# A change to a kernel

A Trainium2 kernel in Tile. Each change is traced through the code before it is run; then its result is given, and at the end why.

## The inputs

From the reference program:

~~~python
D_MODEL = 1024
BATCH = 1
SEQ = 1024
DEPTH = 1
CHUNK = 64
MLSTM_HEADS = 8
MLSTM_HEAD_DIM = D_MODEL // MLSTM_HEADS
MLSTM_WIDTH = MLSTM_HEADS * MLSTM_HEAD_DIM
MLSTM_CONV = 4
GATE_SOFT_CAP = 15.0
HGRN_HEADS = 8
HGRN_EXPAND = D_MODEL // HGRN_HEADS
HGRN_HEAD_DIM = D_MODEL // HGRN_HEADS
HGRN_KEY_WIDTH = HGRN_HEADS * HGRN_EXPAND
HGRN_WIDTH = HGRN_HEADS * HGRN_HEAD_DIM
HGRN_BLOCK = 16
D_FF = 2816
FFN_CONV = 3
RMS_EPS = 1e-6
NEG_BIG = -1e30
PROJ_COLS = (2 * MLSTM_WIDTH, MLSTM_WIDTH, MLSTM_WIDTH, MLSTM_HEADS, MLSTM_HEADS,
             HGRN_KEY_WIDTH, HGRN_KEY_WIDTH, HGRN_WIDTH, HGRN_WIDTH, D_MODEL, D_MODEL)
PROJ_WIDTH = sum(PROJ_COLS)
OFF_MLSTM_F = 4 * MLSTM_WIDTH + MLSTM_HEADS
kernel_name = 'hybrid_mlstm_hgrn2_convffn_adaln'
_first_inputs = setup_inputs
_narrow_inputs = setup_inputs
~~~

The reference program's inputs, by name, type and shape:

~~~text
x: float32 [1, 1024, 1024]
c: float32 [1, 1024]
ada_w: float32 [1, 1024, 6144]
ada_b: float32 [1, 6144]
mix_norm_w: float32 [1, 1024]
in_w: float32 [1, 1024, 10256]
in_b: float32 [1, 10256]
mlstm_conv_w: float32 [1, 4, 2048]
mlstm_conv_b: float32 [1, 2048]
mlstm_norm_w: float32 [1, 1024]
hgrn_lower_bounds: float32 [1, 1024]
hgrn_norm_w: float32 [1, 1024]
out_w: float32 [1, 1024, 1024]
ffn_norm_w: float32 [1, 1024]
ffn_up_w: float32 [1, 1024, 5632]
ffn_conv_w: float32 [1, 3, 5632]
ffn_conv_b: float32 [1, 5632]
ffn_down_w: float32 [1, 2816, 1024]
final_norm_w: float32 [1024]
~~~

## The kernel

This version passes the check below. Parts that the changes do not touch are left out, as marked.

~~~python
import heapq
from contextlib import ExitStack
import concourse.bass as bass
import concourse.tile as tile
from concourse import mybir
from concourse._compat import with_exitstack
F32 = mybir.dt.float32
F32R = mybir.dt.float32r
U8 = mybir.dt.uint8
AF = mybir.ActivationFunctionType
OP = mybir.AluOpType
P = 128
D = 1024
S = 1024
NT = S // P
KD = D // P
NH = 8
DFF = 2816
NF = DFF // P
EPS = 1e-6
CAP = 15.0
NEG = -1e30
OFF_Q, OFF_K, OFF_V, OFF_O, OFF_I = 0, 1024, 2048, 3072, 4096
OFF_HQ, OFF_HF, OFF_HV, OFF_HG, OFF_GA, OFF_GB = 4112, 5136, 6160, 7184, 8208, 9232
PW = 10256
RING = 4
RAW = 4
NJ = NF // 2
WIDE = 1056
MPACE = 3
APACE = 12
FPACE = 5
HPACE = 4
HLEAD = 6
FR0 = 1
AT1 = 5
AT = 6
LO = 4
DN0 = 150
DNPACE = 90
FR = 14
DEFER = 6
H2 = (1, 4, 5, 3)
PAIRS = (0, 4, 1, 2, 5, 3, 6, 7)
KSCALE = float(P) ** -0.5
def bcast_row(ap, off, n):
    return bass.AP(tensor=ap.tensor, offset=ap.offset + off, ap=[[0, P], [1, n]])
def rows_of(ap, off, n):
    return bass.AP(tensor=ap.tensor, offset=ap.offset + off, ap=[[P, n], [1, P]])
@with_exitstack
def trunk(ctx, tc, x, c, ada_w, ada_b, mix_norm_w, in_w, in_b, mlstm_conv_w, mlstm_conv_b,
# ... lines 52 to 54 left out
    PE, ACT, DVE, POOL, SP = nc.tensor, nc.scalar, nc.vector, nc.gpsimd, nc.sync
    PSUM = bass.MemoryType.PSUM
    ctx.enter_context(tc.manual_schedule())
    consts = ctx.enter_context(tc.tile_pool(name="consts", bufs=1))
    hpool = ctx.enter_context(tc.tile_pool(name="hpool", bufs=1))
    wpool = ctx.enter_context(tc.tile_pool(name="wpool", bufs=RING))
    small = ctx.enter_context(tc.tile_pool(name="small", bufs=2))
    vso = ctx.enter_context(tc.tile_pool(name="vso", bufs=1))
    vv = ctx.enter_context(tc.tile_pool(name="vv", bufs=1))
    mm = ctx.enter_context(tc.tile_pool(name="mm", bufs=4, space=PSUM))
    sd = ctx.enter_context(tc.tile_pool(name="sd", bufs=4, space=PSUM))
    mix = ExitStack()
    gt = mix.enter_context(tc.tile_pool(name="gt", bufs=1, side="right"))
    ev = mix.enter_context(tc.tile_pool(name="ev", bufs=2, side="right"))
    pw = mix.enter_context(tc.tile_pool(name="pw", bufs=1, side="right"))
# ... lines 70 to 77 left out
    def mm_bank():
        return mm.tile([P, 512], F32, name="mmb")
    def sd_bank():
        return sd.tile([P, 512], F32, name="sdb")
    clock = {"slot": 0, "seq": 0}
    tasks = []
    def spawn(gen, delay=0):
        clock["seq"] += 1
        heapq.heappush(tasks, (clock["slot"] + delay, clock["seq"], gen))
    def step():
        due, _, gen = heapq.heappop(tasks)
        clock["slot"] = max(clock["slot"], due)
        w = next(gen, None)
        if w is not None:
            spawn(gen, w)
    def tick():
        clock["slot"] += 1
        while tasks and tasks[0][0] <= clock["slot"]:
            step()
    def force(cond):
        while not cond():
            step()
    def later(delay, fn, *a):
        def g():
            fn(*a)
            return
            yield
        spawn(g(), delay)
    def run(gen):
        for _ in gen:
            tick()
    ident = consts.tile([P, P], F32, name="ident")
    ones = consts.tile([P, P], F32, name="ones")
    nhalf = consts.tile([P, 32], F32, name="nhalf")
    negm = gt.tile([P, P], F32, name="negm")
    lmask = gt.tile([P, 64 + 3 * 192], U8, name="lmask")
    POOL.memset(ident, 0.0)
    POOL.affine_select(out=ident, in_=ident, compare_op=OP.not_equal, fill=1.0, base=0,
                       pattern=[[-1, P]], channel_multiplier=1)
    POOL.memset(ones, 1.0)
    POOL.memset(nhalf, -0.5)
    def load_rows(q, r, parts):
        o = 0
        for ap, off, k in parts:
            q.dma_start(out=r[o:o + k, :], in_=rows_of(ap, off, k))
            o += k
        return o
    def rows_to_cols(dst, r, n):
        ps = sd_bank()
        PE.transpose(ps[:, :n], r[:n, :], ident[:n, :n])
        DVE.tensor_copy(dst, ps[:, :n])
    def rstd_into(dst, ms, scale):
        n = dst.shape[-1]
        DVE.tensor_scalar(dst, ms, scale, EPS, op0=OP.mult, op1=OP.add)
        POOL.tensor_tensor(out=dst, in0=dst, in1=nhalf[:, :n], op=OP.pow)
    hi_T = hpool.tile([P, KD, S], F32R, name="hiT")
    lo_T = hpool.tile([P, KD, S], F32R, name="loT")
    class Stream:
        def __init__(self):
            self.items, self.raw, self.parts = [], {}, {}
            self.nload = self.nsplit = 0
            self.wpos = []
        def add(self, srcs, k, n, ready=None):
            self.items.append((srcs, k, n, ready))
            self.wpos.append(len(self.items) - 1)
            return len(self.wpos) - 1
        def load(self):
            i = self.nload
            self.nload += 1
            srcs, k, n, ready = self.items[i]
            if ready is not None:
                force(ready)
            t = wpool.tile([P, WIDE], F32, name="wraw", bufs=RAW)
            v = t[:, :k * n].rearrange("p (k n) -> p k n", k=k)
            for lo, ln, src in srcs:
                SP.dma_start(out=v[:, :, lo:lo + ln], in_=src)
            self.raw[i] = t
        def split(self):
            self.split_hi()()
        def split_hi(self):
# ... lines 158 to 163 left out
            hi = wpool.tile([P, WIDE], F32R, name="whi")
            lo = wpool.tile([P, WIDE], F32R, name="wlo")
# ... lines 166 to 168 left out
            def split_lo(eng=DVE):
                eng.tensor_tensor(out=lo[:, :k * n], in0=t, in1=hi[:, :k * n].bitcast(F32),
                                  op=OP.subtract)
            return split_lo
        def ahead(self, w):
            w = min(w + RING, len(self.wpos) - 1)
            last = self.wpos[w]
            while self.nsplit <= last:
                self.split()
            while self.nload < min(last + 1 + RAW, len(self.items)):
                self.load()
        def after(self, w, delay):
            n = min(w + RING, len(self.wpos) - 1)
            if delay and self.items[self.wpos[n]][1] == KD:
                later(delay, self.ahead, w)
            else:
                self.ahead(w)
        def get(self, w):
            if self.wpos[w] not in self.parts:
                self.ahead(w - RING)
            return self.parts[self.wpos[w]]
    st = Stream()
    def col_src(wm, col, n):
        return wm.rearrange("(k p) n -> p k n", p=P)[:, :, col:col + n]
    def tok_items(wm, col, extra=None):
        r = []
        for j in range(4):
            srcs = [(0, 512, col_src(wm, col, 512)[:, 2 * j:2 * j + 2, :])]
            n = 512
            if extra is not None:
                srcs.append((512, 16, col_src(wm, extra, 16)[:, 2 * j:2 * j + 2, :]))
                n = 528
            r.append(st.add(srcs, 2, n))
        return r
    def feat_item(wm, col):
        return st.add([(0, P, col_src(wm, col, P))], KD, P)
# ... lines 205 to 227 left out
    def feat_half(item, half):
        whi, wlo = st.get(item)
        ps = mm_bank()
        hs = slice(half * 512, half * 512 + 512)
        for k in range(KD):
            for w, a in ((whi, hi_T), (whi, lo_T), (wlo, hi_T)):
                PE.matmul(ps, lhsT=w[:, k, :], rhs=a[:, k, hs],
                          start=(k == 0 and w is whi and a is hi_T),
                          stop=(k == KD - 1 and w is wlo))
            if k < KD - 1:
                yield
        return ps
    def feat_block(item, evac):
        for half in range(2):
            ps = yield from feat_half(item, half)
            if half == 1:
                st.ahead(item)
            evac(half, ps)
            yield
    plan = {}
    modc = consts.tile([P, 16], F32, name="modc")
    cs = consts.tile([P, KD], F32, name="csil")
    def ada_rest():
        def load(i):
            blk, q = divmod(i, 4)
            t = ev.tile([P, 2, 256], F32, name="araw")
            SP.dma_start(out=t, in_=col_src(adaw, 2 * D + blk * 256, 256)[:, 2 * q:2 * q + 2, :])
            return t
        nxt = load(0)
        for blk in range(16):
            a = ev.tile([P, 256], F32, name="adaacc", bufs=1)
# ... lines 259 to 284 left out
    def dn_combine():
        for j in range(NJ):
            r = pw.tile([P, 2, D], F32, name="dnr")
# ... lines 288 to 300 left out
    def combine(eng, o, x, y, op=OP.subtract):
        eng.tensor_tensor(out=o, in0=x, in1=y, op=op)
    def plan_heads(kind, hs):
        for h in hs:
            a, b = (OFF_Q, OFF_K) if kind == "A" else (OFF_HQ, OFF_HF)
            plan[kind, h, 0] = feat_item(inw, a + h * P)
            plan[kind, h, 1] = feat_item(inw, b + h * P)
# ... lines 308 to 320 left out
    bcols = consts.tile([P, 120], F32, name="bcols")
    fcols = consts.tile([P, 176], F32, name="fcols")
    fnc = consts.tile([P, 24], F32, name="fnc")
    cb3 = consts.tile([P, 16], F32, name="cb3")
    lb = consts.tile([P, KD], F32, name="lb")
    olb = consts.tile([P, KD], F32, name="olb")
    nolb = consts.tile([P, KD], F32, name="nolb")
    gmix = consts.tile([P, KD], F32, name="gmix")
    smix = consts.tile([P, 16], F32, name="smix")
    gff = consts.tile([P, KD], F32, name="gff")
    sff = consts.tile([P, KD], F32, name="sff")
    def transposed(src, hf):
        ps = sd_bank()
        for j in range(4):
            PE.transpose(ps[:, j * P:(j + 1) * P], src[:, (hf * 4 + j) * P:(hf * 4 + j + 1) * P], ident)
        return ps.rearrange("p (j t) -> p j t", j=4)
# ... lines 337 to 349 left out
    def modulate_lo(t, d, hfs=(0, 1)):
        ts = slice(t * P, (t + 1) * P)
        for hf in hfs:
            ks = slice(hf * 4, hf * 4 + 4)
            DVE.tensor_tensor(out=lo_T[:, ks, ts], in0=d[:, ks, :], in1=hi_T[:, ks, ts].bitcast(F32),
                              op=OP.subtract)
    def bias_tile(off, extra=None):
        b = ev.tile([P, 528], F32, name="bias")
        ACT.dma_start(out=b[:, :512], in_=bcast_row(in_b, off, 512))
        if extra is not None:
            ACT.dma_start(out=b[:, 512:528], in_=bcast_row(in_b, extra, 16))
        return b
    gpre = gt.tile([P, NT, 16], F32, name="gpre")
    li = gt.tile([P, NT, 8], F32, name="li")
    as_ = gt.tile([P, NT, 8], F32, name="as")
    gs = gt.tile([P, NT, 8], F32, name="gs")
    ebl = gt.tile([P, NT, 8], F32, name="ebl")
    def v_evac(v, bias, first):
        def f(t, ps):
            b3 = bias[:, :512].rearrange("p (h d) -> p h d", h=4)
            if not first:
                DVE.tensor_add(v[:, t, :, 0:P], ps[0].rearrange("p (h d) -> p h d", h=4), b3)
                return
            DVE.tensor_add(v[:, t, 0:2, 0:P], ps[0][:, :256].rearrange("p (h d) -> p h d", h=2),
                           b3[:, 0:2])
            DVE.tensor_add(v[:, t, 2, 0:8], ps[0][:, 256:264], bias[:, 256:264])
            DVE.tensor_add(v[:, t, 2, 8:P], ps[1][:, 0:120], bias[:, 264:384])
            DVE.tensor_add(v[:, t, 3, 0:P], ps[1][:, 120:248], bias[:, 384:512])
            DVE.tensor_add(gpre[:, t, :], ps[1][:, 248:264], bias[:, 512:528])
        return f
    def small_columns():
        r = ev.tile([P, 512], F32, name="ev", bufs=3)
# ... lines 382 to 393 left out
        le = small.tile([P, 32], F32, name="lbt")
# ... lines 395 to 403 left out
        POOL.affine_select(out=negm, in_=negm, compare_op=OP.is_ge, fill=NEG, base=0,
                           pattern=[[1, P]], channel_multiplier=-1)
        yield 4
        def between(v, src, step, dims, lo, width):
            POOL.affine_select(out=v, in_=src, compare_op=OP.is_ge, fill=0.0, base=-lo,
                               pattern=[[-step, dims[0]]] + dims[1], channel_multiplier=1)
            POOL.affine_select(out=v, in_=v, compare_op=OP.is_ge, fill=0.0, base=lo + width - 1,
                               pattern=[[step, dims[0]]] + [[-a, n] for a, n in dims[1]],
                               channel_multiplier=-1)
        mf = ev.tile([P, 512], F32, name="ev", bufs=3)
# ... lines 414 to 416 left out
        for i, m in enumerate((2, 8, 32)):
            yield 2
            nb = P // (4 * m)
            mf = ev.tile([P, 512], F32, name="ev", bufs=3)
# ... lines 421 to 433 left out
        POOL.affine_select(out=triu, in_=ones, compare_op=OP.is_ge, fill=0.0, base=0,
                           pattern=[[1, P]], channel_multiplier=-1)
# ... lines 436 to 438 left out
        DVE.tensor_scalar(u, e, 1.0, None, op0=OP.add)
        ACT.activation(lf, u, AF.Ln)
        DVE.scalar_tensor_tensor(w, u, 1.0, e, op0=OP.subtract, op1=OP.subtract)
# ... lines 442 to 464 left out
    def xload(sp, t, q):
        xt = sp.tile([P, D], F32, name="xt0", bufs=4)
        q.dma_start(out=xt, in_=x2d[t * P:(t + 1) * P, :])
        return xt
    def xsquare(xt, junk):
        s = small.tile([P, 2], F32, name="xss", bufs=4)
        ACT.activation(junk, xt, AF.Square, accum_out=s[:, 0:1])
        return s
    def xT_tile(sp):
        return sp.tile([P, KD, P], F32, name="xT", bufs=3)
    def xscale(xt, s):
        rstd_into(s[:, 1:2], s[:, 0:1], 1.0 / D)
        DVE.tensor_scalar(xt, xt, s[:, 1:2], None, op0=OP.mult)
    with tc.tile_pool(name="start", bufs=1) as sp:
        r0 = sp.tile([P, P], F32, name="r0")
        r1 = sp.tile([P, P], F32, name="r1")
        p1 = sp.tile([P, 32], F32, name="p1")
# ... lines 482 to 484 left out
        big = [vp.tile([P, 2, 2048], F32, name=n) for vp, n in ((vso, "so"), (vv, "v"))]
        slot = lambda k: big[k // 2 % 2][:, k % 2, :]
        acc = sp.tile([P, 2048], F32, name="ada0")
        def ada_load(k):
            SP.dma_start(out=slot(k), in_=adaw[k * P:(k + 1) * P, 0:2048])
# ... lines 490 to 493 left out
        csg = sp.tile([P, KD], F32, name="csg")
# ... lines 495 to 497 left out
        def x_front(t):
            d = xT_tile(sp)
            xscale(xts[t], xsquare(xts[t], d.rearrange("p k t -> p (k t)")))
            dts.append(d)
            pvs.append([transposed(xts[t], hf) for hf in range(2)])
        def ada_cols(q):
            for f in range(4 * q, 4 * q + 4):
                PE.matmul(pms[q % 2][:, f:f + 1], lhsT=acc[:, f * P:(f + 1) * P], rhs=ones[:, 0:1],
                          start=True, stop=True)
# ... lines 507 to 528 left out
        def mix_cols(i):
            ks, fs = slice(i * 4, i * 4 + 4), slice(8 + i * 4, 12 + i * 4)
            DVE.tensor_add(smix[:, ks], pms[i][:, ks], p1[:, 8 + i * 4:12 + i * 4])
            DVE.tensor_add(smix[:, fs], pms[i][:, fs], p1[:, 16 + i * 4:20 + i * 4])
            DVE.scalar_tensor_tensor(gmix[:, ks], smix[:, fs], 1.0, p1[:, ks], op0=OP.add, op1=OP.mult)
        mod0 = lambda i: modulate(0, dts[0], gmix, smix, pvs[0], (DVE, ACT), (i,))
        mix_cols(0)
        mod0(0)
# ... lines 537 to 546 left out
        def late_x(t):
            front = max(FR0, 8 * t - FR)
            at = max(AT1, 8 * t - AT)
            pre = 0 if t < 5 else 8 * t - 34
            yield pre
            xt = xts[t] if t < 4 else xload(sp, t, ACT)
            yield front - pre
            if t > 1:
                xscale(xt, xsquare(xt, acc[:, t % 2 * D:t % 2 * D + D]))
# ... lines 556 to 563 left out
        v_first = vv.tile([P, NT, 4, 129], F32, name="v")
# ... lines 565 to 570 left out
        run(tok_block(plan["A", "v", 0], v_evac(v_first, b1, True), 528,
                      before=lambda t: force(lambda: t in done_x)))
    hds = ExitStack()
    hd = hds.enter_context(tc.tile_pool(name="hd", bufs=1))
    def hdt(shape, tag, dt=F32):
        return hd.tile(shape, dt, name=tag, bufs=2 if tag in ("q", "k") else 1)
    bq = lambda j: bcols[:, j:j + 1]
    convw = lambda tap, j: bcols[:, 48 + tap * 16 + j:49 + tap * 16 + j]
    def conv_head(j, scale, dst):
        pre = hdt([P, 1028], "pre")
        POOL.memset(pre[:, 0:3], 0.0)
        acc = hdt([P, 1028], "acc")
        def work(half):
            hs = slice(half * 512, half * 512 + 512)
            o = half * 512
            for tap in range(3):
                DVE.scalar_tensor_tensor(acc[:, hs], pre[:, o + tap:o + tap + 512], convw(tap, j),
                                         acc[:, hs], op0=OP.mult, op1=OP.add)
                if tap < 2:
                    yield 1
            ACT.activation(dst[:, hs], acc[:, hs], AF.Sigmoid)
            yield 2
            DVE.scalar_tensor_tensor(dst[:, hs], acc[:, hs], scale, dst[:, hs], op0=OP.mult, op1=OP.mult)
        def f(half, ps):
            o = half * 512
            ACT.activation(pre[:, 3 + o:515 + o], ps, AF.Identity, bias=bq(j))
            ACT.activation(acc[:, o:o + 512], ps, AF.Identity, bias=cb3[:, j:j + 1], scale=convw(3, j))
            spawn(work(half), 1)
        return f
    CG = ((0, 1, 2), (3, 4, 5), (6, 7))
    side_done = set()
    def out_mult(so, inited, hl, c0, n, src):
        i = 0
# ... lines 604 to 615 left out
    def mlstm_side(key, prev, hl, h, qx, k, R, prev_fin, inited, ss, den, a):
        while (prev is not None and prev not in side_done) or not (prev_fin is None or prev_fin):
            yield 1
        row = hdt([P, NT, P], "row")
# ... lines 620 to 625 left out
        POOL.tensor_tensor(out=row, in0=row, in1=negm.unsqueeze(1).to_broadcast([P, NT, P]), op=OP.add)
        yield 4
        POOL.tensor_tensor(out=qt, in0=qt, in1=q, op=OP.mult)
# ... lines 629 to 649 left out
        C = k[:, 0:7 * 129].rearrange("p (t d) -> p t d", t=7)
# ... lines 651 to 663 left out
        for cg in CG:
# ... lines 665 to 670 left out
            n = len(cg)
            pv = ps[:, :n * 129].rearrange("p (t d) -> p t d", t=n)
            for i, cc in enumerate(cg):
                ACT.activation(kt[:, cc, :], pv[:, i, 0:P], AF.Square, accum_out=ss[:, hl, cc:cc + 1])
            DVE.tensor_copy(den[:, hl, cg[0]:cg[0] + n], pv[:, :, P])
            out_mult(so, inited, hl, cg[0], n, pv[:, :, 0:P])
            yield MPACE
        head_scale(a[:, hl, :], ss[:, hl, :], den[:, hl, :])
        side_done.add(key)
    def hq_evac(h, qx):
        def f(half, ps):
            d = qx.rearrange("p (t x) -> p t x", t=NT)[:, half * 4:half * 4 + 4, 0:P]
            pv = ps.rearrange("p (t x) -> p t x", t=4)
            ACT.activation(d, pv, AF.Sigmoid, bias=bq(16 + h))
            DVE.scalar_tensor_tensor(d, pv, bq(16 + h), d, op0=OP.add, op1=OP.mult)
        return f
    def hf_evac(h, dst):
        def f(half, ps):
            o = slice(half * 512, half * 512 + 512)
            ACT.activation(dst[:, o], ps, AF.Sigmoid, bias=bq(24 + h))
        return f
    def hgrn_side(key, prev, hl, h, qx, f, R, prev_fin, inited, ss, a):
        yield 1
        while (prev is not None and prev not in side_done) or not (prev_fin is None or prev_fin):
            yield 1
        X = qx.rearrange("p (t x) -> p t x", t=NT)
        Y, Q = X[:, :, 0:P], X[:, :, P:2 * P]
        K = hdt([P, S], "pre")
        f3 = f.rearrange("p (t x) -> p t x", t=NT)
        odd = lambda z: z.rearrange("p t (b two) -> p t b two", two=2)[:, :, :, 1]
        for hf in range(2):
            r = slice(hf * 512, hf * 512 + 512)
# ... lines 703 to 707 left out
        T = hdt([P, S], "row")
# ... lines 709 to 718 left out
        def scores(hf, cols):
            for b in range(2 * hf, 2 * hf + 2):
                ps = sd_bank()
                for i in range(2):
                    cc = 2 * b + i
                    PE.matmul(ps[:, i * 192:i * 192 + 192], lhsT=K[:, cc * P:(cc + 1) * P],
                              rhs=cols(cc), start=True, stop=True)
                yield sc[:, 2 * b:2 * b + 2, :], ps[:, :384].rearrange("p (t x) -> p t x", t=2)
        def select(o, mk, d):
            while len(mk.shape) < len(d.shape):
                mk = mk.unsqueeze(1)
            DVE.copy_predicated(o, mk.to_broadcast(list(d.shape)), d)
        def mul(o, x, y, e=DVE):
            e.tensor_tensor(out=o, in0=x, in1=y, op=OP.mult)
        halves = (slice(0, NT // 2), slice(NT // 2, NT))
        pair = lambda z: z.rearrange("p (t b two) -> p t b two", t=NT, two=2)
        f4, K2 = pair(f), pair(K)
        Y2, Q2 = (z.rearrange("p t (b two) -> p t b two", two=2) for z in (Y, Q))
        t2 = tot[1].rearrange("p (t b) -> p t b", t=NT)
        lanes = []
        for m, lv in ((2, 1), (8, 3), (32, 5)):
            nb = P // (4 * m)
            blocks = lambda z: z.rearrange("p t (b q j) -> p t b q j", q=4, j=m)
            lanes.append((m, nb, tot[lv].rearrange("p (t b q) -> p t b q", t=NT, q=4),
                          tot[lv + 1].rearrange("p (t b q) -> p t b q", t=NT, q=2), blocks(Q), blocks(Y),
                          K.rearrange("p (t b q j) -> p t b q j", t=NT, q=4, j=m),
                          X.rearrange("p t (y b x) -> p t y b x", y=2, x=4 * m)[:, :, :, :, m:]))
        def widen(gi, h):
            m, nb, Tm, T2, Q4, Y4, K4, cols = lanes[gi]
            bc = lambda z: z.unsqueeze(3).to_broadcast([P, NT // 2, nb, m])
            mul(Y4[:, h, :, 1], Q4[:, h, :, 3], bc(Tm[:, h, :, 2]))
            mul(Y4[:, h, :, 2], Q4[:, h, :, 2], bc(Tm[:, h, :, 1]))
            mul(Y4[:, h, :, 3], Y4[:, h, :, 1], bc(Tm[:, h, :, 1]))
        for hf, h in enumerate(halves):
            for o, d in scores(hf, lambda cc: X[:, cc, 0:192]):
                DVE.tensor_mul(o, d[:, :, 0:P], ident.unsqueeze(1).to_broadcast([P, 2, P]))
                select(odd(o), lmask[:, 0:64], d[:, :, P:192])
# ... lines 756 to 760 left out
        for gi, (m, nb, Tm, T2, Q4, Y4, K4, cols) in enumerate(lanes):
            bc = lambda z: z.unsqueeze(3).to_broadcast([P, NT // 2, nb, m])
            mo = 64 + gi * 192
            mk = lmask[:, mo:mo + 96].rearrange("p (b x) -> p b x", b=nb)
# ... lines 765 to 768 left out
            for hf, h in enumerate(halves):
                for o, d in scores(hf, lambda cc: cols[:, cc]):
                    ov = o.rearrange("p t (b x) -> p t b x", b=nb)
                    dy = d[:, :, 0:96].rearrange("p t (b x) -> p t b x", b=nb)
# ... lines 773 to 796 left out
        C = f[:, 0:7 * P].rearrange("p (t d) -> p t d", t=7)
# ... lines 798 to 813 left out
        for b in range(2):
            ps = sd_bank()
            for i in range(4):
# ... lines 817 to 819 left out
                if cc:
                    PE.matmul(o, lhsT=Q[:, cc, :], rhs=C[:, cc - 1, :], start=False, stop=True)
            pv = ps.rearrange("p (t d) -> p t d", t=4)
            for i in range(4):
                cc = 4 * b + i
                ACT.activation(kt[:, cc, :], pv[:, i, :], AF.Square, accum_out=ss[:, hl, cc:cc + 1])
            out_mult(so, inited, hl, 4 * b, 4, pv)
            yield 3
        head_scale(a[:, hl, :], ss[:, hl, :], None)
        side_done.add(key)
    def gate_evac(so, inited, bias, silu):
        def f(t, ps):
            e = ev.tile([P, 512], F32, name="ev", bufs=3)
            DVE.tensor_add(e, ps[0], bias[:, :512])
            g = e
            if silu:
                g = ev.tile([P, 512], F32, name="ev", bufs=3)
# ... lines 837 to 854 left out
    def head_scale(a, ss, den):
        if den is None:
            rstd_into(a, ss, 1.0 / P)
            return
        r = small.tile([P, NT], F32, name="hs_r")
        DVE.tensor_scalar(r, den, -1.0, None, op0=OP.mult)
        DVE.scalar_tensor_tensor(den, den, 1.0, r, op0=OP.max, op1=OP.max)
        DVE.reciprocal(r, den)
        DVE.tensor_mul(ss, ss, r)
        DVE.tensor_mul(ss, ss, r)
        rstd_into(a, ss, 1.0 / P)
        DVE.tensor_mul(a, a, r)
    def split_cols(ps, hf, t):
        ts = slice(t * P, (t + 1) * P)
        pv = ps.rearrange("p (j t) -> p j t", j=4)
        hv = hi_T[:, hf * 4:hf * 4 + 4, ts]
        ACT.activation(hv, pv, AF.Copy)
        DVE.tensor_tensor(out=lo_T[:, hf * 4:hf * 4 + 4, ts], in0=pv, in1=hv.bitcast(F32),
                          op=OP.subtract)
    yt_done = set()
    def gate_row(i, vec, gv, gb):
        SP.dma_start(out=gv, in_=bass.AP(tensor=gate_dram.tensor, offset=gate_dram.offset + i * D,
                                         ap=[[0, P], [1, D]]))
        SP.dma_start(out=gb, in_=bcast_row(ada_b, vec * D, D))
        POOL.tensor_tensor(out=gv, in0=gv, in1=gb, op=OP.add)
        return gv
    def mix_round(g, kind, v, prev_fin):
        A = kind == "A"
        first = A and g == 0
        last = not A and g == 1
        R = {"v": v, "so": None}
        ss = small.tile([P, 4, NT], F32, name="hss")
        den = small.tile([P, 4, NT], F32, name="hden") if A else None
        a = small.tile([P, 4, NT], F32, name="ha")
        inited = set()
        keys = []
        def head(hl):
# ... lines 892 to 894 left out
            if hl >= 2:
                force(lambda: keys[hl - 2] in side_done)
            prev = keys[hl - 1] if hl else None
            qx = hdt([P, 2 * S], "q")
# ... lines 899 to 908 left out
        if not first:
            head(0)
            v = vv.tile([P, NT, 4, 129], F32, name="v")
# ... lines 912 to 914 left out
            run(tok_block(plan[kind, "v", g], v_evac(v, b1, False)))
            force(lambda: prev_fin is None or bool(prev_fin))
            R["v"] = v
        b2 = bias_tile((OFF_O if A else OFF_HG) + g * 512)
        b3 = bias_tile((OFF_GA if A else OFF_GB) + g * 512)
        so = R["so"] = vso.tile([P, NT, 512], F32, name="so")
# ... lines 921 to 926 left out
        nrm = ev.tile([P, 528], F32, name="bias")[:, :512]
        ACT.dma_start(out=nrm, in_=bcast_row(mlstm_norm_w if A else hgrn_norm_w, g * 512, 512))
        head(3)
        gdone = set()
        ybuf, yh = {}, {}
        def fin_load(t):
            rows = slice(t * P, (t + 1) * P)
            if last:
                yb = hdt([P, 2 * S], "q")[:, 0:S] if t % 3 == 2 else hdt([P, S], ("kt", "row")[t % 3])
                SP.dma_start(out=yb[:, :512], in_=y_dram[2][rows, :])
                ybuf[t], yh[t] = yb, yb[:, 512:1024]
            else:
                if t % 2 == 0:
                    ybuf[t // 2] = hdt([P, S], ("kt", "row")[t // 2 % 2])
                yh[t] = ybuf[t // 2][:, t % 2 * 512:t % 2 * 512 + 512]
            SP.dma_start(out=yh[t], in_=y_dram[g][rows, :])
        def fin_scale(t):
            rows = slice(t * P, (t + 1) * P)
            y = ev.tile([P, 512], F32, name="ev", bufs=3) if A else yh[t]
# ... lines 946 to 958 left out
        def fin_split(t):
            for hf in range(2):
                ps = sd_bank()
                for j in range(4):
                    o = hf * 512 + j * P
                    PE.transpose(ps[:, j * P:(j + 1) * P], ybuf[t][:, o:o + P], ident)
                split_cols(ps, hf, t)
            yt_done.add(t)
        def finisher():
            while keys[3] not in side_done:
                yield 1
            if not A:
                fin_load(0)
                fin_load(1)
            yield 2
            for t in range(NT):
                while t not in gdone:
                    yield 1
                fin_scale(t)
                if last and t >= 1:
                    yield 2
                    fin_split(t - 1)
                if not A and t + 2 < NT:
                    fin_load(t + 2)
                yield FPACE - 2 if last else FPACE
            if last:
                yield 4
                fin_split(NT - 1)
            fin_done.append(1)
        fin_done = []
        spawn(finisher(), 1)
        def gate_m():
            while keys[2] not in side_done or not ada_done:
                yield 1
            yield 12
            gates["m"] = gate_row(0, 2, hdt([P, S], "k"), hdt([P, 2 * S], "q")[:, 0:S])
        if last:
            spawn(gate_m(), 1)
        ge = gate_evac(so, inited, b3, False)
        def g_evac(t, ps):
            ge(t, ps)
            if not A:
                POOL.tensor_tensor(out=so[:, t, :], in0=so[:, t, :], in1=nrm, op=OP.mult)
            gdone.add(t)
        run(tok_block(plan[kind, "g", g], g_evac))
        force(lambda: keys[3] in side_done)
        return fin_done
    fd = mix_round(0, "A", v_first, None)
    fd = mix_round(0, "B", None, fd)
    fd = mix_round(1, "A", None, fd)
    fin_done = mix_round(1, "B", None, fd)
    DVE.tensor_add(sff, modc[:, 0:8], fnc[:, 8:16])
    DVE.tensor_add(gff, modc[:, 8:16], fnc[:, 16:24])
    DVE.scalar_tensor_tensor(gff, gff, 1.0, fnc[:, 0:8], op0=OP.add, op1=OP.mult)
    ss1 = consts.tile([P, 2, NT], F32, name="ss1")
    rs1 = consts.tile([P, NT], F32, name="rs1")
    def square(n, t, src, junk):
        ACT.activation(junk, src, AF.Square, accum_out=ss1[:, n, t:t + 1])
    def o_evac(n, seq):
        xts, at = {}, {t: i for i, t in enumerate(seq)}
        def xload(t):
            xt = hdt([P, 1028], "pre" if at[t] % 2 else "acc")
            SP.dma_start(out=xt[:, :512], in_=x2d[t * P:(t + 1) * P, n * 512:n * 512 + 512])
            xn = None
            if n == 1:
                xn = hdt([P, S], "row" if at[t] % 2 else "kt")
                SP.dma_start(out=xn[:, :512], in_=x1_dram[t][:, :512])
            xts[t] = xt, xn
        def f(t, ps):
            if at[t] == 0:
                xload(t)
            if at[t] + 1 < NT:
                xload(seq[at[t] + 1])
            xt, xn = xts[t]
            xv = xt[:, 512:1024]
            DVE.tensor_mul(xv, ps[0], gates["m"][:, n * 512:n * 512 + 512])
            POOL.tensor_tensor(out=xv, in0=xv, in1=xt[:, :512], op=OP.add)
            def rest():
                square(n, t, xv, xt[:, :512])
                SP.dma_start(out=x1_dram[t][:, n * 512:n * 512 + 512], in_=xv)
            if n == 0:
                later(3, rest)
            else:
                spawn(h2_tail(t, xv, xn, rest), 3)
        return f
    h2_done = set()
    run(tok_block(plan["out", 0], o_evac(0, range(NT)), before=lambda t: force(lambda: t in yt_done)))
    force(lambda: bool(fin_done))
    mix.close()
    fzs = ExitStack()
    fz = fzs.enter_context(tc.tile_pool(name="fz", bufs=1, side="right", reuse_waits="tile"))
    sq2 = vso.tile([P, 2, 4, 512], F32R, name="so")
    sq3 = vv.tile([P, 2, 4, 512], F32R, name="v")
    sq4 = fz.tile([P, 2, 4, 512], F32R, name="s4")
    quarter = {
        "a11": (hi_T[:, 0:4, 0:512], lo_T[:, 0:4, 0:512]),
        "a12": (hi_T[:, 4:8, 0:512], lo_T[:, 4:8, 0:512]),
        "a22": (hi_T[:, 4:8, 512:1024], lo_T[:, 4:8, 512:1024]),
        "s1": (hi_T[:, 0:4, 512:1024], lo_T[:, 0:4, 512:1024]),
        "s2": (sq2[:, 0], sq2[:, 1]),
        "s3": (sq3[:, 0], sq3[:, 1]),
        "s4": (sq4[:, 0], sq4[:, 1]),
    }
    stmp = hdt([P, 2, 4, P], "k")
    dts = {}
    def put(name, t, src):
        ts = slice(t % 4 * P, t % 4 * P + P)
        h, l = (q[:, :, ts] for q in quarter[name])
        ACT.activation(h, src, AF.Copy)
        DVE.tensor_tensor(out=l, in0=src, in1=h.bitcast(F32), op=OP.subtract)
    def h2_tail(t, xv, xn, rest):
        rest()
        yield H2[0]
        DVE.tensor_add(rs1[:, t:t + 1], ss1[:, 0, t:t + 1], ss1[:, 1, t:t + 1])
        rstd_into(rs1[:, t:t + 1], rs1[:, t:t + 1], 1.0 / D)
        yield H2[1]
        if t < 4:
            dts[t] = hdt([P, 2, KD, P], "q")
        d = dts[t % 4][:, t // 4]
        for n, s in ((0, xn[:, :512]), (1, xv)):
            DVE.tensor_scalar(xn[:, n * 512:n * 512 + 512], s, rs1[:, t:t + 1], None, op0=OP.mult)
        yield H2[2]
        pvs = [transposed(xn, hf) for hf in range(2)]
        for k in range(KD):
            pv = pvs[k // 4][:, k % 4, :]
            if k < 4:
                ACT.activation(d[:, k, :], pv, AF.Identity, bias=sff[:, k:k + 1], scale=gff[:, k:k + 1])
            else:
                DVE.tensor_scalar(d[:, k, :], pv, gff[:, k:k + 1], sff[:, k:k + 1],
                                  op0=OP.mult, op1=OP.add)
        yield H2[3]
        if t < 4:
            put("a11", t, d[:, 0:4])
            put("a12", t, d[:, 4:8])
        else:
            eng = DVE if t == NT - 1 else POOL
            d0 = dts[t - 4][:, 0]
            s1, s2 = stmp[:, 0], stmp[:, 1]
            combine(eng, s1, d[:, 0:4], d[:, 4:8], OP.add)
            combine(eng, s2, s1, d0[:, 0:4])
            put("a22", t, d[:, 4:8])
            combine(POOL, d[:, 0:4], d0[:, 0:4], d[:, 0:4])
            combine(eng, d0[:, 4:8], d0[:, 4:8], s2)
            yield 1
            put("s2", t, s2)
            put("s3", t, d[:, 0:4])
            put("s1", t, s1)
            yield 1
            put("s4", t, d0[:, 4:8])
        h2_done.add(t)
    uraw, tmps, parts = {}, {}, {}
    def up_load(f):
        r = []
        for j in (f, NF + f):
            w = wpool.tile([P, WIDE], F32, name="wraw", bufs=RAW)[:, :KD * P]
            w = w.rearrange("p (k n) -> p k n", k=KD)
            SP.dma_start(out=w, in_=col_src(upw, j * P, P))
            r.append(w)
        uraw[f] = r
    def up_combine(f):
        ug, uv = uraw[f]
        tt = fz.tile([P, 8, P], F32, name="tt")
        t4 = fz.tile([P, 4, P], F32, name="t4")
        combine(POOL, tt[:, 0:4], uv[:, 0:4], ug[:, 0:4])
        combine(POOL, tt[:, 4:8], uv[:, 4:8], tt[:, 0:4])
        combine(POOL, uv[:, 0:4], uv[:, 4:8], uv[:, 0:4])
        combine(POOL, t4, ug[:, 4:8], tt[:, 4:8])
        tmps[f] = tt, t4
    def two(h, l, src):
        ACT.activation(h, src, AF.Copy)
        DVE.tensor_tensor(out=l, in0=src, in1=h.bitcast(F32), op=OP.subtract)
        return h, l
    def ring(name):
        return wpool.tile([P, WIDE], F32R, name=name)[:, :KD * P].rearrange("p (k n) -> p k n", k=KD)
    def up_split(f, what):
        if what == "d":
            parts[f, what] = two(fz.tile([P, 4, P], F32R, name="whd", bufs=2),
                                 fz.tile([P, 4, P], F32R, name="wld", bufs=2), tmps[f][1])
        else:
            src = tmps[f][0] if what == "b" else uraw[f]["ac".index(what)]
            parts[f, what] = two(ring("whi"), ring("wlo"), src)
    def early(kp):
        (lambda: up_split(0, "a"), lambda: up_split(1, "a"), lambda: None, lambda: None)[kp]()
    up_load(0)
    up_load(1)
    up_combine(0)
    run(tok_block(plan["out", 1], o_evac(1, PAIRS), seq=PAIRS, after=early))
    fw = lambda tap, j: fcols[:, tap * 44 + j:tap * 44 + j + 1]
    fb = lambda j: fcols[:, 132 + j:133 + j]
    banks = {}
    def up_mm(f, bank, what, half, a, first=False, last=False):
        wh, wl = (w[:, half * 4:half * 4 + 4, :] for w in parts[f, what])
        ah, al = quarter[a]
        for k in range(4):
            for i, (w, x) in enumerate(((wh, ah), (wh, al), (wl, ah))):
                PE.matmul(bank, lhsT=w[:, k, :], rhs=x[:, k, :], start=first and k == 0 and i == 0,
                          stop=last and k == 3 and i == 2, skip_group_check=True)
            yield
    def up_head(f):
        nb = mm_bank if f % 2 == 0 else sd_bank
        banks[f] = x, y, w = nb(), nb(), nb()
        yield from up_mm(f, x, "a", 0, "a11", first=True)
        yield from up_mm(f, y, "a", 1, "a12", first=True, last=True)
    zt, z_done = {}, set()
    def up_rest(f):
        x, y, w = banks[f]
        pg = up.tile([P, 1028], F32, name="pg")
        pv = up.tile([P, 1028], F32, name="pv")
        cg = up.tile([P, S], F32, name="cg", bufs=2)
        cv = up.tile([P, S], F32, name="cv", bufs=3)
        for pre in (pg, pv):
            POOL.memset(pre[:, 0:2], 0.0)
        snap = lambda: up.tile([P, 512], F32, name="sn", bufs=3)
        half = lambda h: slice(h * 512, h * 512 + 512)
        body = lambda pre, h: pre[:, 2 + h * 512:514 + h * 512]
        def taps(pre, cnv, j, h):
            for tap in range(2):
                o = h * 512 + tap
                DVE.scalar_tensor_tensor(cnv[:, half(h)], pre[:, o:o + 512], fw(tap, j), cnv[:, half(h)],
                                         op0=OP.mult, op1=OP.add)
        def gate(h):
            ACT.activation(cg[:, half(h)], body(pg, h), AF.Identity, bias=fb(f), scale=fw(2, f))
            yield 1
            taps(pg, cg, f, h)
            ACT.activation(pg[:, half(h)], cg[:, half(h)], AF.Sigmoid)
            yield 2
            DVE.tensor_mul(cg[:, half(h)], cg[:, half(h)], pg[:, half(h)])
        def value(h):
            taps(pv, cv, NF + f, h)
            POOL.tensor_tensor(out=cv[:, half(h)], in0=cv[:, half(h)], in1=cg[:, half(h)], op=OP.mult)
        def store():
            j = f // 2
            yield 1
            if f % 2 == 0:
                zt[j] = cv
                return
            z0, z1 = zt[j], cv
            s12 = up.tile([P, 2, 512], F32, name="s12")
            s4 = up.tile([P, 512], F32, name="s4z")
            combine(POOL, s12[:, 0], z0[:, half(1)], z1[:, half(1)], OP.add)
            combine(POOL, z0[:, half(1)], z0[:, half(0)], z0[:, half(1)])
            combine(POOL, s12[:, 1], s12[:, 0], z0[:, half(0)])
            combine(POOL, s4, z1[:, half(0)], s12[:, 1])
            yield 10
            SP.dma_start(out=zd[j][0], in_=z0)
            SP.dma_start(out=zd[j][1], in_=z1)
            SP.dma_start(out=zd[j][2], in_=s12.rearrange("p a n -> p (a n)"))
            SP.dma_start(out=zd[j][3][:, :512], in_=s4)
            z_done.add(j)
        def finish():
            yield 1
            value(0)
            yield 1
            value(1)
            spawn(store(), 1)
        s1 = snap()
        ACT.activation(s1, x, AF.Copy)
        DVE.tensor_add(body(pg, 0), s1, y)
        spawn(gate(0), 1)
        yield from up_mm(f, x, "b", 1, "s2")
        s2 = snap()
        ACT.activation(s2, x, AF.Copy)
        yield from up_mm(f, w, "c", 0, "s3", first=True)
        s7 = snap()
        ACT.activation(s7, w, AF.Copy)
        yield from up_mm(f, x, "b", 0, "s1")
        s4 = snap()
        ACT.activation(s4, x, AF.Copy)
        POOL.tensor_tensor(out=body(pv, 1), in0=s4, in1=s7, op=OP.add)
        yield from up_mm(f, w, "d", 0, "a22", last=True)
        DVE.tensor_add(body(pg, 1), s2, w)
        spawn(gate(1), 1)
        ACT.activation(cv[:, half(1)], body(pv, 1), AF.Identity, bias=fb(NF + f), scale=fw(2, NF + f))
        yield from up_mm(f, x, "c", 1, "s4", last=True)
        ACT.activation(body(pv, 0), x, AF.Copy)
        ACT.activation(cv[:, half(0)], x, AF.Identity, bias=fb(NF + f), scale=fw(2, NF + f))
        spawn(finish(), 1)
    def prep(f):
        def g():
            if f + 1 < NF:
                up_load(f + 1)
            if f > 1:
                up_combine(f)
                yield 5
                up_split(f, "a")
                yield 5
                up_split(f, "b")
                yield 6
                up_split(f, "d")
                yield 4
                up_split(f, "c")
        spawn(g(), 1)
    def first_prep():
        yield 2
        up_split(0, "b")
        up_split(0, "d")
        up_combine(1)
        yield 4
        up_split(0, "c")
    def second_prep():
        up_load(2)
        yield 6
        up_split(1, "b")
        up_split(1, "d")
        yield 8
        up_split(1, "c")
    spawn(first_prep())
    force(lambda: all(t in h2_done for t in range(4)))
    run(up_head(0))
    run(up_head(1))
    force(lambda: len(h2_done) == NT)
    hds.close()
    up = hds.enter_context(tc.tile_pool(name="up", bufs=1, reuse_waits="tile"))
    spawn(second_prep())
    run(up_rest(0))
    prep(2)
    run(up_rest(1))
    def z_item(j, i, n):
        return zd[j][i][:, n * 512:n * 512 + 512].unsqueeze(1)
    def t_item(j, i, n):
        return td[j][:, i, n * 512:n * 512 + 512].unsqueeze(1)
    def d_item(j, i, n):
        f = 2 * j + i
        return downw[f * P:(f + 1) * P, n * 512:n * 512 + 512].unsqueeze(1)
    phases = ((0, 0, d_item, 0, 0), (1, 0, d_item, 1, 0), (2, 1, t_item, 1, 1), (0, 1, t_item, 0, 1),
              (2, 0, t_item, 0, 0), (1, 1, t_item, 1, 0), (3, 0, d_item, 1, 1))
    st = Stream()
    steps = [[st.add([(0, 512, z_item(j, zi, zn)), (512, 512, src(j, i, n))], 1, D,
                     ready=lambda j=j: j in z_done) for j in range(NJ)] for zi, zn, src, i, n in phases]
    for f in range(2, NF):
        if f + 1 < NF:
            prep(f + 1)
        else:
            for i, d in enumerate((1, 2, 3, 4)):
                later(d, st.load)
            for d in (10, 16, 24):
                later(d, st.split)
        run(up_head(f))
        run(up_rest(f))
    xb = [mm_bank() for _ in range(4)]
    def down_mm(w, bank, t, first=False, last=False):
        h, l = st.get(w)
        ts = slice(t * P, t * P + P)
        for i, (a, b) in enumerate(((h, h), (h, l), (l, h))):
            PE.matmul(bank, lhsT=a[:, 0, ts], rhs=b[:, 0, 512:1024], start=first and i == 0,
                      stop=last and i == 2, skip_group_check=True)
    def down_phase(ws, bk, first, last, hold=0):
        n = NJ - hold
        for j in range(n):
            for t in range(4):
                down_mm(ws[j], bk[t], t, first and j == 0, last and j == NJ - 1)
                if t < 3:
                    yield
            st.ahead(ws[j])
            yield
        for t in range(4) if hold else ():
            for j in range(n, NJ):
                down_mm(ws[j], bk[t], t, False, last and j == NJ - 1)
                if j < NJ - 1:
                    yield
            finish_last(t)
            yield
    run(down_phase(steps[0], xb, True, False))
    force(lambda: len(z_done) == NJ)
    hds.close()
    fzs.close()
    dz = ctx.enter_context(tc.tile_pool(name="dz", bufs=1, reuse_waits="tile"))
    dy = ctx.enter_context(tc.tile_pool(name="dy", bufs=1, side="right", reuse_waits="tile"))
    xo = dz.tile([P, NT, D], F32, name="xo")
    fnw = dz.tile([P, D], F32, name="fnw")
    gb = dz.tile([P, D], F32, name="gb")
    def rows():
        ACT.dma_start(out=fnw, in_=bcast_row(final_norm_w, 0, D))
        gates["f"] = gate_row(1, 5, dy.tile([P, D], F32, name="gf"), gb)
        yield 4
        for t in range(NT):
            SP.dma_start(out=xo[:, t, :], in_=x1_dram[t])
            yield 4
    def snapshot(name, bk):
        s = dy.tile([P, 4, 512], F32, name=name)
        for t in range(4):
            ACT.activation(s[:, t, :], bk[t], AF.Copy)
        return s
    def add_out(t, n, c):
        r = slice(n * 512, n * 512 + 512)
        POOL.tensor_tensor(out=c, in0=c, in1=gates["f"][:, r], op=OP.mult)
        POOL.tensor_tensor(out=xo[:, t, r], in0=xo[:, t, r], in1=c, op=OP.add)
        yield 4
        square(n, t, xo[:, t, r], c)
    def final(t, end=False):
        DVE.tensor_add(rs1[:, t:t + 1], ss1[:, 0, t:t + 1], ss1[:, 1, t:t + 1])
        rstd_into(rs1[:, t:t + 1], rs1[:, t:t + 1], 1.0 / D)
        yield 1 if end else 4
        for n in range(2):
            r = slice(n * 512, n * 512 + 512)
            DVE.scalar_tensor_tensor(xo[:, t, r], xo[:, t, r], rs1[:, t:t + 1], fnw[:, r],
                                     op0=OP.mult, op1=OP.mult)
            if end:
                (SP, ACT)[n].dma_start(out=out2d[t * P:(t + 1) * P, r], in_=xo[:, t, r])
        if not end:
            SP.dma_start(out=out2d[t * P:(t + 1) * P, :], in_=xo[:, t, :])
    def finish_last(t):
        r = slice(512, 1024)
        DVE.tensor_mul(tail[:, t % 2, :], xb[t], gates["f"][:, r])
        DVE.tensor_add(xo[:, t, r], xo[:, t, r], tail[:, t % 2, :])
        square(1, t, xo[:, t, r], tail[:, t % 2, :])
        spawn(final(t, t == 3), 1)
    def g_c11():
        for t in range(4):
            DVE.tensor_add(s1[:, t, :], s1[:, t, :], yb[t])
        for t in range(4):
            yield from add_out(t, 0, s1[:, t, :])
    def g_c22():
        for t in range(4):
            POOL.tensor_tensor(out=s4[:, t, :], in0=s4[:, t, :], in1=s7[:, t, :], op=OP.add)
            yield from add_out(t + 4, 1, s4[:, t, :])
            yield 2
    def g_c21():
        for t in range(4):
            DVE.tensor_add(s2[:, t, :], s2[:, t, :], wb[t])
        for t in range(4):
            yield from add_out(t + 4, 0, s2[:, t, :])
            yield 3
            yield from final(t + 4)
    spawn(rows(), 1)
    s1 = snapshot("sa", xb)
    yb = [sd_bank() for _ in range(4)]
    run(down_phase(steps[1], yb, True, True))
    spawn(g_c11(), 1)
    run(down_phase(steps[2], xb, False, False))
    s2 = snapshot("sb", xb)
    wb = [sd_bank() for _ in range(4)]
    run(down_phase(steps[3], wb, True, False))
    s7 = snapshot("sc", wb)
    run(down_phase(steps[4], xb, False, False))
    s4 = snapshot("sa", xb)
    spawn(g_c22(), 1)
    run(down_phase(steps[5], wb, False, True))
    spawn(g_c21(), 1)
    tail = dz.tile([P, 2, 512], F32, name="gb")
    run(down_phase(steps[6], xb, False, True, 4))
    force(lambda: not tasks)
_INS = ['x', 'c', 'ada_w', 'ada_b', 'mix_norm_w', 'in_w', 'in_b', 'mlstm_conv_w', 'mlstm_conv_b',
        'mlstm_norm_w', 'hgrn_lower_bounds', 'hgrn_norm_w', 'out_w', 'ffn_norm_w', 'ffn_up_w',
        'ffn_conv_w', 'ffn_conv_b', 'ffn_down_w', 'final_norm_w']
def kernel(**inputs):
    import numpy as _np
    import concourse.bacc as _bacc
    import concourse.tile as _tile
    from concourse import mybir as _mybir
    from concourse.bass_utils import run_bass_kernel_spmd as _run
    nc = _bacc.Bacc("TRN2", target_bir_lowering=False, num_devices=1,
                    dynamic_dma_scratch_size=1024)
    arrays, args = {}, []
    for name in _INS:
        a = _np.ascontiguousarray(inputs[name])
        arrays[f"in_{name}_dram"] = a
        args.append(nc.dram_tensor(f"in_{name}_dram", a.shape, _mybir.dt.from_np(a.dtype),
                                   kind="ExternalInput").ap())
    args.append(nc.dram_tensor("out_0_dram", (1, S, D), _mybir.dt.float32, kind="ExternalOutput").ap())
    with _tile.TileContext(nc) as tc:
        trunk(tc, *args)
    r = _run(nc, [arrays], core_ids=[0])
    return r.results[0]["out_0_dram"]
~~~

## The check

Each version is built for the chip and then run in the instruction-level simulator with its race detector on. The run must end, and the outputs must be finite and agree with the reference within bounds. A version can fail by a data race, a semaphore race, a deadlock, NaN or inf, wrong values, a read of memory that it has not written, or a refusal by the build. The simulator fills memory that was never written with NaN and refuses most reads of bytes that still belong to an earlier tile. Tile gives a tile its slot at its first write; tiles of one tag take their slots in the order in which the code first writes them, while other ready work may be reordered; a deadlock over slots is found when the kernel is built.

## Change 1, to the kernel above

~~~diff
--- before.py
+++ after.py
@@ -1159,15 +1159,15 @@
         banks[f] = x, y, w = nb(), nb(), nb()
         yield from up_mm(f, x, "a", 0, "a11", first=True)
         yield from up_mm(f, y, "a", 1, "a12", first=True, last=True)
-    zt, z_done = {}, set()
+    zt, z_done, gate_done = {}, set(), set()
     def up_rest(f):
         x, y, w = banks[f]
+        force(lambda: f == 0 or f - 1 in gate_done)
         pg = up.tile([P, 1028], F32, name="pg")
-        pv = up.tile([P, 1028], F32, name="pv")
+        pv = vpre[0]
         cg = up.tile([P, S], F32, name="cg", bufs=2)
         cv = up.tile([P, S], F32, name="cv", bufs=3)
-        for pre in (pg, pv):
-            POOL.memset(pre[:, 0:2], 0.0)
+        DVE.memset(pg[:, 0:2], 0.0)
         snap = lambda: up.tile([P, 512], F32, name="sn", bufs=3)
         half = lambda h: slice(h * 512, h * 512 + 512)
         body = lambda pre, h: pre[:, 2 + h * 512:514 + h * 512]
@@ -1180,9 +1180,12 @@
             ACT.activation(cg[:, half(h)], body(pg, h), AF.Identity, bias=fb(f), scale=fw(2, f))
             yield 1
             taps(pg, cg, f, h)
+            yield 2
             ACT.activation(pg[:, half(h)], cg[:, half(h)], AF.Sigmoid)
-            yield 2
+            yield 1
             DVE.tensor_mul(cg[:, half(h)], cg[:, half(h)], pg[:, half(h)])
+            if h == 1:
+                gate_done.add(f)
         def value(h):
             taps(pv, cv, NF + f, h)
             POOL.tensor_tensor(out=cv[:, half(h)], in0=cv[:, half(h)], in1=cg[:, half(h)], op=OP.mult)
@@ -1269,6 +1272,8 @@
     force(lambda: len(h2_done) == NT)
     hds.close()
     up = hds.enter_context(tc.tile_pool(name="up", bufs=1, reuse_waits="tile"))
+    vpre = [up.tile([P, 1028], F32, name="pv")]
+    DVE.memset(vpre[0][:, 0:2], 0.0)
     spawn(second_prep())
     run(up_rest(0))
     prep(2)
~~~

### Trace

1. Hunks in order.
 - `gate_done` is a new Python set beside `zt, z_done`; no memory.
 - In `up_rest`: a `force` on `f - 1 in gate_done`; `pv = vpre[0]` in place of a fresh tile of tag "pv" per `f`; the memset of both `pre[:, 0:2]` on POOL becomes `DVE.memset(pg[:, 0:2], 0.0)`.
 - In `gate`: `yield 2` now stands before the Sigmoid and `yield 1` after it; `gate_done.add(f)` for `h == 1`.
 - After `up` is opened: one "pv" tile [128, 1028] F32 is made, and its columns 0:2 are zeroed once on DVE.
 No PSUM bank, matmul flag, shape or semaphore line is altered.

2. Names. `vpre` is assigned after `up = hds.enter_context(...)` and before `run(up_rest(0))`. `up_rest` is a closure that reads it when run, as it already does with `up`. `gate_done` exists before the first `gate`. Both are bound in time.

3. Do columns 0:2 of the shared `pv` stay zero for all 22 values of `f`? The writers of `pv` are `POOL.tensor_tensor(out=body(pv, 1)...)`, columns 514:1026, and `ACT.activation(body(pv, 0), x, AF.Copy)`, columns 2:514. `taps(pv, ...)` only reads, from columns 0:512 up to 513:1025. Sigmoid scratch goes to `pg`, never `pv`. So one memset serves every trip, and each column read has a writer: 0:2 the memset, 2:1026 the two bodies of the current `f`.

4. Does `pg` still need its memset per trip? `ACT.activation(pg[:, half(0)], ...)` writes columns 0:512 and destroys the zeros, and each `f` has a new `pg` tile anyway. The line `DVE.memset(pg[:, 0:2], 0.0)` remains per `f`, before `taps(pg, cg, f, 0)`. The later Sigmoid for half 0 stops at 511, while the taps of half 1 start at 512; the carried columns 512 and 513 survive. Half 1's Sigmoid is emitted after its own taps. The content is right.

5. Slots for `gate(1)` of a trip. Let `spawn(gate(1), 1)` happen at slot s. The following "c" `up_mm` yields four times, so ticks s+1 to s+4 occur. At s+1 the Identity is emitted; s+2 the taps; s+4 the Sigmoid; s+5 the multiply and `gate_done.add`. Formerly the multiply came at s+4. `spawn(finish(), 1)` comes at s+4, so `finish` begins at s+5, does `value(0)` at s+6 and `value(1)` at s+7.
 Does `value(1)` read `cg` before the gate product is emitted? The multiply at s+5 precedes s+7, so it does not. For `gate(0)`, spawned sixteen ticks earlier than `gate(1)`, the product is finished long before.

6. First trips: `run(up_rest(0))`, `prep(2)`, `run(up_rest(1))` have no `up_head` between. At the start of `up_rest(1)` the slot is s+4 and gate(1) of 0 still owes its multiply. The `force` pops the heap: the gate entry (due s+5) was pushed during tick s+4, before `finish` and `prep(2)` were spawned, so its sequence number is lower. It runs, adds 0, and the force ends. The heap is not empty, so `heappop` cannot fail. Without the force the new `pg` would be written ahead of the old tile's last read; the force closes that. Re-entry is not possible: `up_rest` is driven by `run`, not by a heap entry.

7. Middle and last trip: for f = 2 to 21, `run(up_head(f))` gives eight ticks first. The preceding gate finishes on the first of them (s+5), so the force returns at once. For f = 0 the first clause is true. For f = 21 nothing waits on its gate but `finish`, and `store` adds to `z_done`, which is forced before `hds.close()`.

8. Sharing `pv`: can trip f+1 overwrite it before `value` of f is emitted? The first write in f+1 is `body(pv, 1)`, after "b", "c" and "b", twelve yields. For f = 0 to 1, `value(0)` and `value(1)` are due one and two ticks after the force left the slot at s+5. They are emitted first, so Tile sees the earlier DVE reads and orders the POOL and ACT writes after them. Other trips have twenty yields. In the removed form the write of a new "pv" came at the head of `up_rest(1)`, before those reads; the new form is later, hence easier.

9. Does moving the memsets to DVE make a cycle? The DVE memset of `pg` for f+1 waits for the previous tile's readers: the ACT Identity and Sigmoid, and the DVE taps and multiply, all emitted earlier by step 6. Those need only earlier work. The next DVE instruction on `pg`, `DVE.tensor_add(body(pg, 0), s1, y)`, needed the slot anyway. No wait points at a later DVE entry.

10. The early `DVE.memset(vpre[0][:, 0:2], 0.0)` takes bytes of the closed `hd` pool. `force(lambda: len(h2_done) == NT)` precedes it, so every `h2_tail`, including `rest()` with its DMA, has been emitted. The remaining tasks (`first_prep`, `second_prep`) use `fz` and `wpool`. So the memset waits only for earlier instructions. The "pv" tag has bufs=1 and a single tile, so it is never handed on inside the pool; the pool closes after `z_done` is full, hence after the last taps.

11. Weight ring: the forced extra slot in trip 1 moves delayed tasks one slot nearer. `prep(2)` begins at due s+5, and `up_split(2, "a")` is ten or so slots... the count: s+5, then 5 more, so s+10. It takes the ring slot of (0, "b"), whose last matmuls were emitted in `up_rest(0)`. `up_split(2, "b")` at s+15 takes that of (0, "c"), also emitted in full. No slot wait on unissued matmuls arises.

12. Legality and space: an F32 VectorE memset in SBUF at partition 0 is ordinary; the Trainium skill lists `memset` among VectorE instructions. The pool holds the same tags and sizes as before, so its total is unchanged.

13. Weighing: no fault was found. The riskiest new access is the DVE memset of `pg` in `up_rest(1)` against the open gate of trip 0, closed by `force(lambda: f == 0 or f - 1 in gate_done)`; next is the shared `pv`, closed by the two-tick lead of `value`. The forecast is a pass, with a small remainder for how the builder places the reordered first writes.

Verdict before the run: it passes the check (chance of passing: 90 in 100).

### Result

The version passed the check.

## Why change 1 passed

A near version deadlocked:

~~~text
DeadlockException: Deadlock detected!
Tile wraw_10592 (needed by I-10593, InstDMACopy from kernel.py::1115) is waiting for a slot of tag 'wraw' (without tag= or offset=, a tile's tag is its name) of pool 'wpool' (bufs=4); all of that tag's slots are held by wraw_10372, wraw_10374, wraw_10476, wraw_10478.
Tile pg_10465 (needed by I-10468, InstMemset from kernel.py::1169) is waiting for a slot of tag 'pg' (without tag= or offset=, a tile's tag is its name) of pool 'up' (bufs=1); all of that tag's slots are held by pg_10362.
If the tiles on a line above must be live at the same time, raise bufs= for their tag or give some of them another tag.
[cut]
~~~

From that version to this one:

~~~diff
--- before.py
+++ after.py
@@ -1160,7 +1160,8 @@
         yield from up_mm(f, x, "a", 0, "a11", first=True)
         yield from up_mm(f, y, "a", 1, "a12", first=True, last=True)
-    zt, z_done = {}, set()
+    zt, z_done, gate_done = {}, set(), set()
     def up_rest(f):
         x, y, w = banks[f]
+        force(lambda: f == 0 or f - 1 in gate_done)
         pg = up.tile([P, 1028], F32, name="pg")
         pv = vpre[0]
@@ -1184,4 +1185,6 @@
             yield 1
             DVE.tensor_mul(cg[:, half(h)], cg[:, half(h)], pg[:, half(h)])
+            if h == 1:
+                gate_done.add(f)
         def value(h):
             taps(pv, cv, NF + f, h)
~~~

The weakest place is the start of `run(up_rest(1))`, the only trip with no `up_head` directly before it. Let `gate(1)` of trip 0 be spawned at slot s. With `yield 2` before the Sigmoid and `yield 1` after it, the Sigmoid comes at s+4 and `DVE.tensor_mul(...)`, the last reader of the old `pg`, at s+5. `up_rest(0)` ends at s+4. Without the force, `DVE.memset(pg[:, 0:2], 0.0)` for the new tile is emitted before that multiply, on the same engine. Tag `pg` has one slot, so the memset waits for a release that needs an instruction behind it.

The near version's message shows this: `pg_10465`, needed by the InstMemset, waits while `pg_10362` holds the slot. The message does not name the missing reader; by the count above, the multiply is the only access to the old `pg` not yet emitted. The `wraw` line is likely a follow-on.

`force(lambda: f == 0 or f - 1 in gate_done)`, with the `add` after the multiply, emits it first. From f = 2, `up_head` gives eight ticks, so the gate has already ended. The kernel before the change emitted the multiply at s+4, inside `up_rest(0)`.

The deciding rules, that a slot frees only after its old tile's accessors and that under `tc.manual_schedule()` each engine issues its instructions in the order written, are Tile's; the message shows the slot still held, and the code shows the emission order. The single `pv` also holds: its columns 0:2 are written once, and trip 1's first body write follows both `value` calls.

On a chip. No chip run of this version is shown, and a pass in the simulator leaves that open.

The trace in hindsight. The forecast was right, and step 6 decided it: the force emits trip 0's multiply before the new `pg`.

Step 8 is false: "due one and two ticks after the force left the slot at s+5". `finish` is first resumed at s+6, so `value(0)` and `value(1)` come at s+7 and s+8, two and three ticks after. The first `pv` write still follows, after twelve ticks. Step 5's "`value(0)` at s+6 and `value(1)` at s+7" fails for trip 0 for the same reason. Step 13's "two-tick lead of `value`" is false too: `value(1)` at s+8 leads the first `pv` write of trip 1, emitted after tick s+17, by nine ticks.

Step 11 is false: "so s+10" and "at s+15". `prep(2)` is first resumed at s+6, giving s+11 and s+16. Its claim that the forced slot "moves delayed tasks one slot nearer" is false as well: the tasks left pending, `finish` and `prep(2)`, are resumed on trip 1's first tick with or without the force.

Step 10 is false: "The remaining tasks (`first_prep`, `second_prep`)". `first_prep` had ended by the end of the sixteen `up_head` ticks, and `second_prep` is spawned after the memset.

Step 9 counts the Sigmoid among the readers of `pg`; it writes `pg`, and the memset waits for it all the same.

The pass settles the doubt over slot waits in this build.

To carry over. When yields in a spawned task move the last use of a single-slot tile later, count the ticks to the next first write of that tag in every trip, above all one that lacks the usual work between; if the count falls short, look for a line that forces the old use out first.
